# A change to a kernel

A Trainium2 kernel in Tile for eight cores. Each change is traced through the code before it is run; then its result is given, and at the end why.

## The inputs

From the reference program:

~~~python
D_MODEL = 1024
BATCH = 1
SEQ = 1024
DEPTH = 1
CHUNK = 64
Q_BLOCK = 128
EPS = 1e-6
CONV_CH = D_MODEL
CONV_WIDTH = 31
MLA_HEADS = 8
QK_NOPE = 128
QK_ROPE = 64
V_DIM = 128
Q_LORA = D_MODEL // 4
KV_LORA = D_MODEL // 4
ROPE_THETA = 10000.0
PEER_HEADS = 8
PEER_KEYS = 128
PEER_EXPERTS = PEER_KEYS * PEER_KEYS
PEER_QDIM = 256
PEER_TOPK = 16
TOKEN_BLOCK = 128
IN_SIZES = (CONV_CH, CONV_CH, Q_LORA, KV_LORA, QK_ROPE, D_MODEL, D_MODEL)
IN_COLS = sum(IN_SIZES)
IN_SPLITS = [int(i) for i in np.cumsum(IN_SIZES)[:-1]]
kernel_name = "hybrid_conformer_mla_peer_block"
_drawn_inputs = setup_float32
def setup_float32(seed: int = 0) -> dict:
    key = jax.random.key(0)
    ks = jax.random.split(key, 24)
    def nrm(k, shape, scale):
        return jax.random.normal(k, shape, dtype=jnp.float32) * scale
    def gain(k, shape):
        return 1.0 + nrm(k, shape, 0.02)
    L = DEPTH
    return {
        "x": nrm(ks[0], (BATCH, SEQ, D_MODEL), 1.0),
        "norm_mix_g": gain(ks[1], (L, D_MODEL)),
        "w_in": nrm(ks[2], (L, D_MODEL, IN_COLS), D_MODEL ** -0.5),
        "b_gate": nrm(ks[3], (L, 2, D_MODEL), 0.02),
        "conv_dw": nrm(ks[4], (L, CONV_WIDTH, CONV_CH), CONV_WIDTH ** -0.5),
        "conv_dw_b": nrm(ks[5], (L, CONV_CH), 0.02),
        "conv_ln_g": gain(ks[6], (L, CONV_CH)),
        "conv_ln_b": nrm(ks[7], (L, CONV_CH), 0.02),
        "conv_w_pw": nrm(ks[8], (L, CONV_CH, D_MODEL), CONV_CH ** -0.5),
        "q_norm_g": gain(ks[9], (L, Q_LORA)),
        "w_q_up": nrm(ks[10], (L, Q_LORA, MLA_HEADS * (QK_NOPE + QK_ROPE)), Q_LORA ** -0.5),
        "kv_norm_g": gain(ks[11], (L, KV_LORA)),
        "w_kv_up": nrm(ks[12], (L, KV_LORA, MLA_HEADS * (QK_NOPE + V_DIM)), KV_LORA ** -0.5),
        "mla_w_o": nrm(ks[13], (L, MLA_HEADS * V_DIM, D_MODEL), (MLA_HEADS * V_DIM) ** -0.5),
        "w_out": nrm(ks[14], (L, D_MODEL, D_MODEL), D_MODEL ** -0.5),
        "norm_ffn_g": gain(ks[15], (L, D_MODEL)),
        "peer_w_q": nrm(ks[16], (L, D_MODEL, PEER_HEADS * PEER_QDIM), D_MODEL ** -0.5),
        "peer_sub_keys": nrm(ks[17], (L, PEER_HEADS, 2, PEER_KEYS, PEER_QDIM // 2), (PEER_QDIM // 2) ** -0.5),
        "peer_u": nrm(ks[18], (L, PEER_EXPERTS, D_MODEL), D_MODEL ** -0.5),
        "peer_v": nrm(ks[19], (L, PEER_EXPERTS, D_MODEL), D_MODEL ** -0.5),
        "norm_final_g": gain(ks[20], (D_MODEL,)),
    }
def setup_float32(seed=0):
    import zlib
    import numpy as np
    out = dict(_drawn_inputs(seed))
    spreads = {}
    factors = {'norm_mix_g': 6.937,
     'b_gate': 8.0,
     'conv_dw_b': 4.627,
     'conv_ln_g': 7.296,
     'conv_ln_b': 8.0,
     'q_norm_g': 8.0,
     'kv_norm_g': 8.0,
     'norm_ffn_g': 8.0,
     'peer_w_q': 3.954,
     'peer_sub_keys': 3.959,
     'peer_u': 4.358,
     'peer_v': 3.944,
     'norm_final_g': 2.951}
    for name, (base, spread) in spreads.items():
        noise = np.random.default_rng([zlib.crc32(name.encode()), seed]).standard_normal(out[name].shape)
        drawn = base * np.exp(spread * noise) if base else spread * noise
        out[name] = __import__('jax').numpy.asarray(drawn.astype(out[name].dtype))
    for name, factor in factors.items():
        out[name] = (out[name] * factor).astype(out[name].dtype)
    return out
def setup_inputs():
    return {k: jnp.asarray(v).astype(jnp.bfloat16) for k, v in setup_float32(0).items()}
~~~

## The kernel

This version passes the check below. Parts that the changes do not touch are left out, as marked.

~~~python
import math
from contextlib import ExitStack
import numpy as np
import concourse.bass as bass
from concourse import mybir
from concourse.kernels.custom_comms.mesh import (
    tile_mesh_allgather_device,
    tile_mesh_alltoall_device,
    tile_mesh_einops_device,
)
F32 = mybir.dt.float32
F16 = mybir.dt.float16
BF = mybir.dt.bfloat16
I32 = mybir.dt.int32
U32 = mybir.dt.uint32
AF = mybir.ActivationFunctionType
OP = mybir.AluOpType
GROUPS = [list(range(8))]
EPS = 1e-6
SEQ = 1024
NCAND = 54
NPE = 17
NDV = 6
CAND = [(0, 1, 0, 16), (1, 1, 16, 8), (2, 2, 24, 5), (4, 4, 34, 3), (8, 8, 46, 1)]
def input_shard_spec():
    m = ("core_a", "core_b", "hbm")
    return {
        "x": (None, m, None),
        "conv_dw": (None, None, m),
        "conv_dw_b": (None, m),
        "w_q_up": (None, None, m),
        "w_kv_up": (None, None, m),
        "peer_u": (None, m, None),
        "peer_v": (None, m, None),
    }
def _tables():
    pos = np.arange(SEQ, dtype=np.float32)
    inv = np.float32(10000.0) ** (-np.arange(0, 64, 2, dtype=np.float32) / np.float32(64))
# ... lines 39 to 43 left out
    sel = np.zeros((128, 240), np.float32)
# ... lines 45 to 48 left out
def kernel(tc, ins, outs):
# ... lines 50 to 52 left out
    d_loc = nc.inline_tensor(loc_np, name="t_loc")
    d_ct = nc.inline_tensor(ct_np, name="t_ct")
    d_id = nc.inline_tensor(id_np, name="t_id")
    d_blk = nc.inline_tensor(np.tile(np.eye(32, dtype=np.float32), (4, 4)), name="t_blk")
    d_sel = nc.inline_tensor(sel_np, name="t_sel")
    pid = nc.partition_id()
    V, A, T, G, S = nc.vector, nc.scalar, nc.tensor, nc.gpsimd, nc.sync
    KB = 1024
    def bc(ap, shape):
        return ap.broadcast_to(shape)
    with ExitStack() as es:
        main = es.enter_context(tc.tile_pool(name="main", bufs=1))
        pers = es.enter_context(tc.tile_pool(name="pers", bufs=1))
        ps = es.enter_context(tc.tile_pool(name="ps", bufs=4, space=bass.MemoryType.PSUM))
        psb = es.enter_context(tc.tile_pool(name="psb", bufs=2, space=bass.MemoryType.PSUM))
        def at(off, shape, dt, name):
            return main.tile(shape, dt, name=name, offset=off)
        def mm1(name="mm"):
            return ps.tile([128, 512], F32, name=name, tag="mm")
        def mm1h(name="mmh", dt=F16):
            return ps.tile([128, 1024], dt, name=name, tag="mm")
        def mm2(name="big"):
            return psb.tile([128, 1024], F32, name=name, tag="big")
        early = es.enter_context(ExitStack())
        ep = early.enter_context(tc.tile_pool(name="ep", bufs=1))
        w_in = ins["w_in"][0]
        x = pers.tile([128, 1024], BF, name="x")
        S.dma_start(out=x[:], in_=ins["x"][0])
        gmix = at(84 * KB, [128, 1024], BF, "gmix")
        S.dma_start(out=gmix[:], in_=ins["norm_mix_g"][0:1, :].broadcast_to([128, 1024]))
        idf = pers.tile([128, 128], F32, name="idf")
        S.dma_start(out=idf[:], in_=d_id[:])
        wqkv = at(0, [128, 8, 576], BF, "wqkv")
        S.dma_start(out=wqkv[:], in_=w_in[:, 2048:2624].rearrange("(k p) c -> p k c", p=128))
        loc = at(13 * KB, [128, 128], F32, "loc")
        S.dma_start(out=loc[:], in_=d_loc[bass.ds(pid * 128, 128), :])
        gq = at(14 * KB, [128, 512], BF, "gq")
        S.dma_start(out=gq[:, 0:256], in_=ins["q_norm_g"][0:1, :].broadcast_to([128, 256]))
        S.dma_start(out=gq[:, 256:512], in_=ins["kv_norm_g"][0:1, :].broadcast_to([128, 256]))
# ... lines 92 to 97 left out
        npow = pers.tile([128, 2], F32, name="npow")
        V.memset(npow[:], -0.5)
        warm = pers.tile([128, 2], F32, name="warm")
        A.activation(out=warm[:], in_=npow[:], func=AF.Exp)
        onesf = pers.tile([128, 128], F32, name="onesf")
        V.memset(onesf[:], 1.0)
        onesm = pers.tile([128, 128], F16, name="onesm")
        V.memset(onesm[:], 1.0 / 1024)
        onesb = pers.tile([128, 2], BF, name="onesb")
        V.memset(onesb[:], 1.0 / 1024)
        u = ep.tile([128, 30 + SEQ], F16, name="u")
        V.memset(u[:, 0:30], 0.0)
        def rstd_of(pool, ss, n, name, w=1, sl=slice(0, 128), eng=None):
            r = pool.tile([128, w], F32, name=name)
            (G if eng is None else eng).tensor_scalar(out=r[sl], in0=ss, scalar1=1.0 / n, scalar2=EPS, op0=OP.mult, op1=OP.add)
            r2 = pool.tile([128, w], F32, name=name + "p")
            G.tensor_tensor(out=r2[sl], in0=r[sl], in1=npow[sl, 0:w], op=OP.pow)
            return r2
        wz = at(130 * KB, [128, 512], F16, "wz")
        V.memset(wz[:], 0.0)
        wps = mm1("wps")
        for _ in range(9):
            T.matmul(wps[:], wz[:, 0:128], wz[:], start=True, stop=True)
        wide = ep.tile([128, 1024], F32, name="wide")
        ss = ep.tile([128, 1], F32, name="ss")
        A.activation(out=wide[:], in_=x[:], func=AF.Square, accum_out=ss[:])
        rs = rstd_of(ep, ss[:], 1024, "rs0")
        idh = pers.tile([128, 128], F16, name="idh")
        idb = pers.tile([128, 128], BF, name="idb")
        A.copy(out=idh[:], in_=idf[:])
        A.copy(out=idb[:], in_=idf[:])
        n = ep.tile([128, 1024], F32, name="n", tag="wide2")
# ... lines 130 to 132 left out
        nhi = ep.tile([128, 8, 128], F16, name="nhi")
        nlo = ep.tile([128, 8, 128], F16, name="nlo", tag="nlo")
# ... lines 135 to 145 left out
        zqa, zqb = mm1("zqa"), mm1("zqb")
# ... lines 147 to 150 left out
        atm = ep.tile([128, 640], F32, name="atm", tag="wide2")
        agq = at(16 * KB, [128, 512], F16, "agq")
        agk = at(17 * KB, [128, 640], F16, "agk")
        aq = at(112 * KB, [128, 8, 4, 128], F16, "aq")
        ak = at(120 * KB, [128, 8, 5, 128], F16, "ak")
        ss2 = ep.tile([128, 2], F32, name="ss2")
        A.activation(out=wide[:, 0:256], in_=zqa[:, 0:256], func=AF.Square, accum_out=ss2[:, 0:1])
        rsq = rstd_of(ep, ss2[:, 0:1], 256, "rsq")
        V.scalar_tensor_tensor(out=atm[:, 0:256], in0=zqa[:, 0:256], scalar=rsq[:, 0:1], in1=gq[:, 0:256], op0=OP.mult, op1=OP.mult)
        A.activation(out=wide[:, 256:512], in_=zqb[:, 0:256], func=AF.Square, accum_out=ss2[:, 1:2])
        rsk = rstd_of(ep, ss2[:, 1:2], 256, "rsk")
        ra = at(15 * KB, [128, 64], F32, "ra")
        rb = at(15 * KB + 512, [128, 64], F32, "rb")
        V.tensor_tensor(out=ra[:], in0=zqb[:, 256:320], in1=loc[:, 0:64], op=OP.mult)
        V.tensor_tensor(out=rb[:, 0:32], in0=zqb[:, 288:320], in1=loc[:, 64:96], op=OP.mult)
        V.tensor_tensor(out=rb[:, 32:64], in0=zqb[:, 256:288], in1=loc[:, 96:128], op=OP.mult)
# ... lines 167 to 170 left out
        V.scalar_tensor_tensor(out=atm[:, 256:512], in0=zqb[:, 0:256], scalar=rsk[:, 0:1], in1=gq[:, 256:512], op0=OP.mult, op1=OP.mult)
# ... lines 172 to 174 left out
        A.copy(out=agq[:, 0:256], in_=aps[:, 0:256])
        V.tensor_tensor(out=agq[:, 256:512], in0=aps[:, 0:256], in1=agq[:, 0:256], op=OP.subtract)
# ... lines 177 to 182 left out
        A.copy(out=agk[:, 0:256], in_=aps2[:, 0:256])
        V.tensor_tensor(out=agk[:, 256:512], in0=aps2[:, 0:256], in1=agk[:, 0:256], op=OP.subtract)
        A.copy(out=agk[:, 512:640], in_=aps2[:, 256:384])
        V.tensor_tensor(out=agk[64:128, 512:640], in0=aps2[64:128, 256:384], in1=agk[64:128, 512:640], op=OP.subtract)
# ... lines 187 to 189 left out
        rows = ep.tile([128, 128], BF, name="rows")
        V.memset(rows[:], 0.0)
        V.tensor_copy(out=rows[0:64, 0:1], in_=agk[0:64, 639:640])
        wq = ep.tile([128, 2, 192], BF, name="wq")
        wkv = ep.tile([128, 2, 256], BF, name="wkv")
        for t_ in (wq[0:1, 0, 0:1], wkv[0:1, 0, 0:1], ct[0:1, 0:1]):
            V.tensor_copy(out=t_, in_=agk[64:65, 639:640])
        S.dma_start(out=wq[:], in_=ins["w_q_up"][0].rearrange("(k p) c -> p k c", p=128))
        S.dma_start(out=wkv[:], in_=ins["w_kv_up"][0].rearrange("(k p) c -> p k c", p=128))
        S.dma_start(out=rows[0:31, :], in_=ins["conv_dw"][0])
        S.dma_start(out=rows[31:32, :], in_=ins["conv_dw_b"][:, :])
        S.dma_start(out=rows[32:40, :], in_=ins["conv_ln_g"][0].rearrange("(k c) -> k c", k=8))
        S.dma_start(out=rows[40:48, :], in_=ins["conv_ln_b"][0].rearrange("(k c) -> k c", k=8))
        S.dma_start(out=rows[48:64, :], in_=ins["b_gate"][0].rearrange("a (k c) -> (a k) c", c=128))
        S.dma_start(out=ct[:], in_=d_ct[:])
        wq2 = ep.tile([128, 2, 128], BF, name="wq2")
        V.tensor_copy(out=wq2[:, :, 0:64], in_=wq[:, :, 128:192])
        V.tensor_scalar(out=wq2[:, :, 64:96], in0=wq[:, :, 160:192], scalar1=-1.0, scalar2=None, op0=OP.mult)
        V.tensor_copy(out=wq2[:, :, 96:128], in_=wq[:, :, 128:160])
        ksb = ep.tile([128, 16, 128], BF, name="ksb")
        uraw = [at((64 + 8 * b) * KB, [128, 4, 1024], BF, f"uraw{b}") for b in range(4)]
        wg = [at((32 + 8 * b) * KB, [128, 8, 512], BF, f"wg{b}") for b in range(4)]
        gffn = pers.tile([128, 1024], BF, name="gffn")
        sel = pers.tile([128, 240], F16, name="sel")
        blk = pers.tile([128, 128], F32, name="blk")
        gfin = pers.tile([128, 256], BF, name="gfin")
        for t_ in [t[0:1, 0, 0:1] for t in wg] + [gffn[0:1, 0:1], blk[0:1, 0:1], sel[0:1, 0:1]] + [gfin[32 * q : 32 * q + 1, 0:1] for q in range(4)] + [t[0:1, 0, 0:1] for t in uraw]:
            V.tensor_copy(out=t_, in_=ak[0:1, 0, 0, 0:1]) if t_.shape[0] == 1 else None
        for b in range(4):
            S.dma_start(out=wg[b][:], in_=w_in[:, 2624 + 512 * b : 3136 + 512 * b].rearrange("(k p) c -> p k c", p=128))
        for b in range(4):
            S.dma_start(out=uraw[b][:], in_=ins["peer_u"][0, b * 512 : (b + 1) * 512, :].rearrange("(i p) d -> p i d", p=128))
# ... lines 222 to 232 left out
        for hf in range(2):
            tb = ep.tile([128, 512], F32, name="tb", tag="wide")
            A.activation(out=tb[:], in_=pab[hf, 1][:], func=AF.Tanh, scale=0.5)
            V.scalar_tensor_tensor(
                out=u[:, 30 + hf * 512 : 30 + (hf + 1) * 512], in0=tb[:], scalar=1.0, in1=pab[hf, 0][:], op0=OP.add, op1=OP.mult
            )
        tp = mm1h("tp", BF)
        T.transpose(tp[:, 0:128], rows[:], idb[:])
        dwT = ep.tile([128, 31], F32, name="dwT")
        V.tensor_scalar(out=dwT[:], in0=tp[:, 0:31], scalar1=0.5, scalar2=None, op0=OP.mult)
        vec = ep.tile([128, 17], F32, name="vec")
        V.tensor_copy(out=vec[:], in_=tp[:, 31:48])
# ... lines 245 to 252 left out
        accd = at(105 * KB, [128, 1024], F32, "accd")
        def side_taps():
            nd = NPE + NDV
            for j in range(nd, 31):
# ... lines 257 to 271 left out
            G.tensor_tensor(out=accp[:], in0=accp[:], in1=accd[:], op=OP.add)
        def two_pass(dst, lhs_of, src_of):
            first = True
            for k in range(2):
                for lo in range(2):
                    T.matmul(dst, lhs_of(k), src_of(k, lo), start=first, stop=(k == 1 and lo == 1))
                    first = False
        qk = at(132 * KB, [128, 2, 2, 1024], F16, "qk")
        qr = ep.tile([128, 2, 1024], F16, name="qr")
        v = ep.tile([128, 8, 128], F16, name="v")
        qa = ep.tile([128, 1024], F32, name="qa", tag="wide")
        qb = ep.tile([64, 1024], F32, name="qb", tag="wide2")
        p_ = mm2("qrp")
        for hf in range(2):
# ... lines 286 to 288 left out
            )
        V.tensor_tensor(out=qa[:], in0=p_[:], in1=ct[:], op=OP.mult)
        for which, (w, src) in enumerate(((wq, aq), (wkv, ak))):
            p_ = mm2("qkp")
            for hf in range(2):
                two_pass(
                    p_[:, hf * 512 : (hf + 1) * 512], lambda k: w[:, k, 0:128],
                    lambda k, lo: src[:, hf * 4 : hf * 4 + 4, k + 2 * lo, :],
                )
            A.copy(out=qk[:, which, 0, :], in_=p_[:])
            V.tensor_tensor(out=qk[:, which, 1, :], in0=p_[:], in1=qk[:, which, 0, :], op=OP.subtract)
            if which == 0:
                V.tensor_tensor(out=qb[:], in0=qa[0:64, :], in1=qa[64:128, :], op=OP.add)
                A.copy(out=qr[0:64, 0, :], in_=qb[:])
                V.tensor_tensor(out=qr[0:64, 1, :], in0=qb[:], in1=qr[0:64, 0, :], op=OP.subtract)
# ... lines 304 to 314 left out
        wpq = [at((64 + 8 * b) * KB, [128, 8, 512], BF, f"wpq{b}") for b in range(4)]
        def load_wpq(b):
            S.dma_start(out=wpq[b][:], in_=ins["peer_w_q"][0, :, b * 512 : b * 512 + 512].rearrange("(k p) c -> p k c", p=128))
        ys = ep.tile([128, 8, 128], F16, name="ys")
        yr = ep.tile([128, 8, 128], F16, name="yr")
        thg = ep.tile([128, 16, 128], F16, name="thg")
        UT = [at(i * 2 * KB, [128, 8, 128], BF, f"UT{i}") for i in range(16)]
        def f_conv():
            cps = [mm1("cp"), mm1("cp")]
            for j in range(NPE):
                for hf in range(2):
                    T.matmul(cps[hf][:], diag[:, j, :], u[:, hf * 512 + j : hf * 512 + j + 512], start=(j == 0), stop=(j == NPE - 1))
                    yield
            for hf in range(2):
                V.tensor_tensor(
                    out=ys[:, hf * 4 : hf * 4 + 4, :].rearrange("p r t -> p (r t)"), in0=cps[hf][:],
                    in1=accp[:, hf * 512 : hf * 512 + 512], op=OP.add,
                )
            tile_mesh_alltoall_device(tc, yr[:], ys[:], replica_groups=GROUPS, stream="b")
        keyT = pers.tile([128, 16, 128], BF, name="keyT")
        def f_keys():
            for b in range(2):
                kp = mm1h("kp", BF)
                for j in range(8):
                    T.transpose(kp[:, j * 128 : (j + 1) * 128], ksb[:, b * 8 + j, :], idb[:])
                A.copy(out=keyT[:, b * 8 : b * 8 + 8, :].rearrange("p a t -> p (a t)"), in_=kp[:])
                yield
        def f_gates():
            for m4 in range(4):
                gp = mm1("gp")
                for j in range(4):
# ... lines 346 to 356 left out
                    yield
        def f_ut():
            for i in range(12):
                ur = uraw[i // 4][:, i % 4, :]
                up = mm1h("up", BF)
                for k in range(8):
                    T.transpose(up[:, k * 128 : (k + 1) * 128], ur[:, k * 128 : (k + 1) * 128], idb[:])
                    if k == 3:
                        yield
                (A.copy if i % 2 else V.tensor_copy)(out=UT[i][:].rearrange("p k e -> p (k e)"), in_=up[:])
                yield
        ysl = ep.tile([128, 8, 128], F16, name="ysl", tag="nlo")
        def f_ln():
# ... lines 370 to 372 left out
            yc = ep.tile([128, 8, 128], F32, name="yc", tag="wide")
            V.tensor_tensor(out=yc[:], in0=yr[:], in1=bc(mup[:, 0:128].unsqueeze(1), [128, 8, 128]), op=OP.subtract)
            ysq = ep.tile([128, 8, 128], BF, name="ysq", tag="ys")
# ... lines 376 to 382 left out
            for k in range(8):
                T.matmul(vap[:, 0:1], ysq[:, k, :], onesb[:, 0:1], start=(k == 0), stop=(k == 7))
            vr = rstd_of(ep, vap[:, 0:1], 1.0, "vr", eng=V)
            dr = ep.tile([128, 128], F32, name="dr")
            V.tensor_scalar(out=dr[:], in0=idf[:], scalar1=vr[:, 0:1], scalar2=None, op0=OP.mult)
            yield
            vbp = mm1("vbp")
# ... lines 390 to 395 left out
            yt = ep.tile([128, 8, 128], F32, name="yt", tag="wide2")
# ... lines 397 to 399 left out
        def f_all():
# ... lines 401 to 411 left out
            for _ in gates:
                yield
                cnt += 1
                if cnt == 5:
                    for _z in conv:
                        pass
                if cnt in (17, 23, 27):
# ... lines 419 to 426 left out
        gens = [f_all()]
        def fill(cnt):
            while cnt > 0 and gens:
                try:
                    next(gens[0])
                    cnt -= 1
                except StopIteration:
                    gens.pop(0)
        osend = ep.tile([128, 8, 128], F16, name="osend")
        scale = 1.0 / math.sqrt(192.0)
        stt = {}
        def scores(i):
            L = (i + 1) * 128
# ... lines 440 to 452 left out
            mx = ep.tile([128, 1], F32, name="mx", bufs=2)
            V.reduce_max(out=mx[:], in_=sp[:, 0:L], axis=mybir.AxisListType.X)
            nm = ep.tile([128, 1], F32, name="nm", bufs=2)
            V.tensor_scalar(out=nm[:], in0=mx[:], scalar1=-scale, scalar2=None, op0=OP.mult)
            pe = ep.tile([128, 1024], F16, name="pe", bufs=2)
            sm = ep.tile([128, 1], F32, name="sm", bufs=2)
            A.activation(out=pe[:, 0:L], in_=sp[:, 0:L], func=AF.Exp, bias=nm[:, 0:1], scale=scale, accum_out=sm[:])
            rc = ep.tile([128, 1], F32, name="rc", bufs=2)
# ... lines 461 to 463 left out
        def transposes(i):
            L = (i + 1) * 128
            pe = stt[i]
            tpp = mm1h("tpp")
            for b in range(i + 1):
                T.transpose(tpp[:, b * 128 : (b + 1) * 128], pe[:, b * 128 : (b + 1) * 128], idh[:])
            pT = ep.tile([128, 1024], F16, name="pT", bufs=2)
            V.tensor_copy(out=pT[:, 0:L], in_=tpp[:, 0:L])
            stt[i] = pT
        def pv(i):
            pT = stt[i]
            ot = mm1("ot")
            for b in range(i + 1):
                T.matmul(ot[:, 0:128], v[:, b, :], pT[:, b * 128 : (b + 1) * 128], start=(b == 0), stop=(b == i))
            A.copy(out=osend[:, i, :], in_=ot[:, 0:128])
# ... lines 479 to 488 left out
        orv = ep.tile([128, 8, 128], F16, name="orv")
        tile_mesh_alltoall_device(tc, orv[:], osend[:], replica_groups=GROUPS, stream="a")
        fill(1000)
        for b in range(3):
            G.tensor_copy(out=wpq[b][0:1, 0, 0:1], in_=orv[0:1, 0, 0:1])
            load_wpq(b)
        S.dma_start(out=gffn[:], in_=ins["norm_ffn_g"][0:1, :].broadcast_to([128, 1024]))
        mg = ep.tile([128, 8, 128], F16, name="mg", tag="yr")
        t0_ = ep.tile([128, 1024], F32, name="br0", tag="wide")
        t1_ = ep.tile([128, 1024], F32, name="br1", tag="wide2")
        for t_, j, w, src in ((t0_, 0, lambda k: wpw[:, k], ysl), (t1_, 1, lambda k: wo[k // 4][:, k % 4], orv)):
# ... lines 500 to 521 left out
        for b in range(2):
            ub = psb.tile([128, 2, 8, 128], BF, name="ub", tag="big")
# ... lines 524 to 528 left out
        h = pers.tile([128, 1024], F32, name="h")
        wide2_ = ep.tile([128, 1024], F32, name="wide2_", tag="wide")
        hss2 = pers.tile([128, 2], F32, name="hss2")
        hss = pers.tile([128, 1], F32, name="hss")
        hg = ep.tile([128, 1024], F32, name="hg", tag="wide2")
        for b in range(2):
            cs = slice(b * 512, b * 512 + 512)
            V.scalar_tensor_tensor(out=h[:, cs], in0=hps[b][:], scalar=0.5, in1=x[:, cs], op0=OP.mult, op1=OP.add)
            A.activation(out=wide2_[:, cs], in_=h[:, cs], func=AF.Square, accum_out=hss2[:, b : b + 1])
            (V if b else G).tensor_tensor(out=hg[:, cs], in0=h[:, cs], in1=gffn[:, cs], op=OP.mult)
        G.tensor_tensor(out=hss[:], in0=hss2[:, 0:1], in1=hss2[:, 1:2], op=OP.add)
        rs3 = rstd_of(pers, hss[:], 1024, "rs3")
        xn = ep.tile([128, 1024], F16, name="xn", tag="osend")
        V.tensor_scalar(out=xn[:], in0=hg[:], scalar1=rs3[:, 0:1], scalar2=None, op0=OP.mult)
        fill(1000)
        xp = mm1h("xp")
        xnT = pers.tile([128, 8, 128], F16, name="xnT")
        for k in range(8):
            T.transpose(xp[:, k * 128 : (k + 1) * 128], xn[:, k * 128 : (k + 1) * 128], idh[:])
        V.tensor_copy(out=xnT[:].rearrange("p k t -> p (k t)"), in_=xp[:])
        for i in range(12, 16):
            (A.copy if i % 2 else V.tensor_copy)(out=UT[i][:], in_=ubs[(i - 12) // 2][:, i % 2])
        early.close()
        late = es.enter_context(ExitStack())
        lp = late.enter_context(tc.tile_pool(name="lp", bufs=1))
# ... lines 554 to 573 left out
        V.tensor_copy(out=Vt[0:1, 0, 0:1], in_=xa[0:1, 0, 0:1])
        S.dma_start(out=Vt[:], in_=ins["peer_v"][0].rearrange("(i p) d -> p i d", p=128))
        for q in range(4):
            S.dma_start(
                out=gfin[32 * q : 32 * q + 32, :],
                in_=ins["norm_final_g"][q * 256 : q * 256 + 256].rearrange("(o c) -> o c", o=1).broadcast_to([32, 256]),
            )
        S.dma_start(out=sel[:], in_=d_sel[:])
        S.dma_start(out=blk[:], in_=d_blk[:])
        iit = lp.tile([128, 128, 16], F16, name="iit")
        G.iota(out=iit[:], pattern=[[1, 128], [0, 16]], base=0, channel_multiplier=0, allow_small_or_imprecise_dtypes=True)
        Hg = [lp.tile([128, 8, 128], F16, name=f"Hg{i}") for i in range(16)]
        def u_tile(i):
            p_ = mm2("hu")
            for hf in range(2):
                for k in range(8):
                    T.matmul(
                        p_[:, hf * 512 : (hf + 1) * 512], UT[i][:, k, :], xa[:, hf * 4 : hf * 4 + 4, k * 128 : (k + 1) * 128],
                        start=(k == 0), stop=(k == 7),
                    )
            A.activation(out=Hg[i][:].rearrange("p r t -> p (r t)"), in_=p_[:], func=AF.Gelu_apprx_tanh)
        u_tile(0)
        tv = lp.tile([128, 16, 16], F32, name="tv")
        ti = lp.tile([128, 16, 16], U32, name="ti")
        for j in range(16):
            V.max(out=tv[:, j, 0:8], in_=sc[:, j, :])
            V.max_index(out=ti[:, j, 0:8], in_max=tv[:, j, 0:8], in_values=sc[:, j, :])
            s2 = lp.tile([128, 128], F32, name="s2", bufs=2)
# ... lines 602 to 604 left out
        tf = lp.tile([128, 16, 16], F32, name="tf")
        V.tensor_copy(out=tf[:], in_=ti[:])
        tvr = tv[:].rearrange("p (h c) k -> p h c k", c=2)
        tfr = tf[:].rearrange("p (h c) k -> p h c k", c=2)
        t1 = lp.tile([128, 8, 16], F32, name="t1")
        V.tensor_scalar(out=t1[:], in0=tfr[:, :, 0, :], scalar1=128.0, scalar2=None, op0=OP.mult)
        cand = at(88 * KB + 0, [128, 8, NCAND], F32, "cand")
        code = at(88 * KB + 1792, [128, 8, NCAND], F32, "code")
        for (r0, nr, c0, w) in CAND:
            sh = [128, 8, nr, w]
            def view(t):
                return t[:, :, c0 : c0 + nr * w].rearrange("p h (a b) -> p h a b", a=nr)
            V.tensor_tensor(
# ... lines 618 to 622 left out
        qn = lp.tile([128, NCAND], F32, name="qn")
        G.iota(out=qn[:], pattern=[[-1, NCAND]], base=NCAND, channel_multiplier=0, allow_small_or_imprecise_dtypes=True)
        qn8 = bc(qn[:].unsqueeze(1), [128, 8, NCAND])
        V.scalar_tensor_tensor(out=code[:], in0=qn8, scalar=16384.0, in1=code[:], op0=OP.mult, op1=OP.add)
        th = lp.tile([128, 8, 16], F32, name="th")
        def top16(dst, src, nm):
            for hh in range(8):
                V.max(out=dst[:, hh, 0:8], in_=src[:, hh, :])
                c2 = lp.tile([128, NCAND], F32, name="c2", bufs=2)
                V.match_replace(out=c2[:], in_to_replace=dst[:, hh, 0:8], in_values=src[:, hh, :], imm_value=-3.0e38)
                V.max(out=dst[:, hh, 8:16], in_=c2[:])
# ... lines 634 to 636 left out
        V.tensor_tensor(out=msk[:], in0=cand[:], in1=bc(th[:, :, 15:16], csh), op=OP.is_ge)
        ex = at(88 * KB + 5376, [128, 8, NCAND], F32, "ex")
        V.tensor_tensor(out=ex[:], in0=cand[:], in1=bc(th[:, :, 0:1], csh), op=OP.subtract)
        for i in range(1, 5):
            u_tile(i)
        A.activation(out=ex[:], in_=ex[:], func=AF.Exp)
        V.tensor_tensor(out=code[:], in0=code[:], in1=msk[:], op=OP.mult)
        V.tensor_tensor(out=ex[:], in0=ex[:], in1=qn8, op=OP.add)
        V.tensor_tensor(out=ex[:], in0=ex[:], in1=msk[:], op=OP.mult)
        c16 = lp.tile([128, 8, 16], F32, name="c16")
        e16 = lp.tile([128, 8, 16], F32, name="e16")
        top16(c16, code, "b")
        top16(e16, ex, "c")
        ci = lp.tile([128, 8, 16], I32, name="ci")
        V.tensor_copy(out=ci[:], in_=c16[:])
        cj = lp.tile([128, 3, 8, 16], I32, name="cj")
        V.tensor_scalar(out=cj[:, 0], in0=ci[:], scalar1=7, scalar2=127, op0=OP.logical_shift_right, op1=OP.bitwise_and)
        V.tensor_scalar(out=cj[:, 1], in0=ci[:], scalar1=127, scalar2=None, op0=OP.bitwise_and)
        V.tensor_scalar(out=cj[:, 2], in0=ci[:], scalar1=14, scalar2=None, op0=OP.logical_shift_right)
        cf = lp.tile([128, 3, 8, 16], F32, name="cf")
        V.tensor_copy(out=cf[:], in_=cj[:])
        V.tensor_tensor(out=e16[:], in0=e16[:], in1=cf[:, 2], op=OP.subtract)
        zs = lp.tile([128, 8], F32, name="zs")
        V.reduce_sum(out=zs[:], in_=e16[:], axis=mybir.AxisListType.X)
        V.reciprocal(out=zs[:], in_=zs[:])
        V.tensor_tensor(out=cf[:, 2], in0=e16[:], in1=bc(zs[:].unsqueeze(2), [128, 8, 16]), op=OP.mult)
# ... lines 663 to 667 left out
        cT = lp.tile([128, 3, 128], F16, name="cT")
        V.tensor_copy(out=cT[:].rearrange("p a t -> p (a t)"), in_=cp_[:, 0:384])
# ... lines 670 to 673 left out
        Gs = [at((96 + 8 * b) * KB, [128, 128, 32], F16, f"Gs{b}") for b in range(2)]
        def g_chunk(g):
            c, s = g // 2, g % 2
            ts = slice(g * 16, g * 16 + 16)
            sh = [128, 128, 16]
            V.tensor_tensor(out=o1t[:], in0=iit[:], in1=bc(cT[:, 0, ts].unsqueeze(1), sh), op=OP.is_equal)
            V.tensor_tensor(out=ogt[:], in0=o1t[:], in1=bc(cT[:, 2, ts].unsqueeze(1), sh), op=OP.mult)
            V.tensor_tensor(out=o2t[:], in0=iit[:], in1=bc(cT[:, 1, ts].unsqueeze(1), sh), op=OP.is_equal)
            for t4 in range(4):
                gp = mm1("gg")
                for tt in range(4):
                    t = t4 * 4 + tt
                    T.matmul(gp[:, tt * 128 : (tt + 1) * 128], o2t[:, :, t], ogt[:, :, t], start=True, stop=True)
                o = s * 16 + t4 * 4
                A.copy(
                    out=Gs[c % 2][:, :, o : o + 4].rearrange("p i t -> p t i"),
                    in_=gp[:].rearrange("p (t i) -> p t i", t=4),
                )
            if s == 1:
                tile_mesh_alltoall_device(
                    tc, Gr[c][:], Gs[c % 2][:].rearrange("p (s i) t -> p s (i t)", s=8), replica_groups=GROUPS, stream="b"
                )
# ... lines 696 to 699 left out
        oas = [at((96 + 4 * c) * KB, [128, 8, 256], BF, f"oa{c}") for c in range(4)]
        obs = [at(29 * KB + 512 * b, [128, 256], BF, f"ob{b}") for b in range(2)]
        fsq = at(28 * KB, [128, 256], F32, "fsq")
        hq = at(24 * KB, [128, 4, 256], F32, "hq")
        for c in range(4):
            for q in range(4):
                S.dma_start(
                    out=hq[32 * q : 32 * q + 32, c, :], in_=h[32 * c : 32 * c + 32, q * 256 : q * 256 + 256]
                )
        pos_ = [at((16 + 2 * b) * KB, [128, 1024], F16, f"po{b}") for b in range(2)]
        rrs = [at((20 + 2 * b) * KB, [128, 1024], F16, f"rr{b}") for b in range(2)]
        out_v = out[0].rearrange("(r c t) (q f) -> c q t r f", r=8, c=4, q=4)
        fin = {}
        def v_group(m):
            c, mm = m // 2, m % 2
            po = pos_[mm]
            for hf in range(2):
                vp_ = mm1("vo")
                for i in range(16):
                    T.matmul(vp_[:], Ac[c % 2][:, i, mm, :], Vt[:, i, hf * 512 : (hf + 1) * 512], start=(i == 0), stop=(i == 15))
                (V.tensor_copy if hf else A.copy)(out=po[:, hf * 512 : (hf + 1) * 512], in_=vp_[:])
            tile_mesh_einops_device(
                tc, rrs[mm][:], po[:], rearrange="R (S p) f -> S (R p) f", sizes={"S": 8}, replica_groups=GROUPS, stream="a"
            )
        def f_group(m):
            c, mm = m // 2, m % 2
            if mm == 0:
                fin[c] = mm2("fin")
            for q in range(4):
                w = 2 * q + mm
                T.matmul(
                    fin[c][:, 0:256], sel[:, 112 - 16 * w : 240 - 16 * w], rrs[mm][:, q * 256 : q * 256 + 256],
                    start=(mm == 0 and q == 0), stop=(mm == 1 and q == 3),
                )
        def finish(c):
            fss = lp.tile([128, 1], F32, name=f"fss{c}")
            V.tensor_tensor(out=hq[:, c, :], in0=fin[c][:, 0:256], in1=hq[:, c, :], op=OP.add)
            A.activation(out=fsq[:], in_=hq[:, c, :], func=AF.Square, accum_out=fss[:])
            T.matmul(fin[c][:, 512:513], blk[:], fss[:], start=True, stop=True)
            rs4 = rstd_of(lp, fin[c][:, 512:513], 1024, f"rs4{c}", eng=V)
            ob = obs[c % 2]
            V.scalar_tensor_tensor(out=ob[:], in0=hq[:, c, :], scalar=rs4[:, 0:1], in1=gfin[:], op0=OP.mult, op1=OP.mult)
            tile_mesh_allgather_device(tc, oas[c][:], ob[:], "R p f -> S p R f", replica_groups=GROUPS, stream="b")
            for q in range(4):
                S.dma_start(out=out_v[c, q], in_=oas[c][32 * q : 32 * q + 32])
        for c in range(4):
# ... lines 746 to 752 left out
            for mm in range(2):
                m = c * 2 + mm
                v_group(m)
                if m > 0:
                    f_group(m - 1)
                    if mm == 0:
                        finish(c - 1)
        f_group(7)
        finish(3)
~~~

## The check

Each version is built for the chip and then run in the instruction-level simulator with its race detector on. The run must end, and the outputs must be finite and agree with the reference within bounds. A version can fail by a data race, a semaphore race, a deadlock, NaN or inf, wrong values, a read of memory that it has not written, or a refusal by the build. The simulator fills memory that was never written with NaN and refuses most reads of bytes that still belong to an earlier tile. Tile gives a tile its slot at its first write; tiles of one tag take their slots in the order in which the code first writes them, while other ready work may be reordered; a deadlock over slots is found when the kernel is built.

## Change 1, to the kernel above

~~~diff
--- before.py
+++ after.py
@@ -19,7 +19,7 @@
 EPS = 1e-6
 SEQ = 1024
 NCAND = 54
-NPE = 17
+NPE = 15
 NDV = 6
 CAND = [(0, 1, 0, 16), (1, 1, 16, 8), (2, 2, 24, 5), (4, 4, 34, 3), (8, 8, 46, 1)]
 def input_shard_spec():
@@ -54,6 +54,7 @@
     d_ct = nc.inline_tensor(ct_np, name="t_ct")
     d_id = nc.inline_tensor(id_np, name="t_id")
     d_blk = nc.inline_tensor(np.tile(np.eye(32, dtype=np.float32), (4, 4)), name="t_blk")
+    d_blkl = nc.inline_tensor(np.tile(np.eye(16, dtype=np.float32), (8, 4)), name="t_blkl")
     d_sel = nc.inline_tensor(sel_np, name="t_sel")
     pid = nc.partition_id()
     V, A, T, G, S = nc.vector, nc.scalar, nc.tensor, nc.gpsimd, nc.sync
@@ -95,10 +96,9 @@
                 out=wab[:, j],
                 in_=w_in[:, bass.ds(pid * 128 + j * 1024, 128)].rearrange("(k p) c -> p k c", p=128),
             )
-        npow = pers.tile([128, 2], F32, name="npow")
-        V.memset(npow[:], -0.5)
         warm = pers.tile([128, 2], F32, name="warm")
-        A.activation(out=warm[:], in_=npow[:], func=AF.Exp)
+        V.memset(warm[:], 0.0)
+        A.activation(out=warm[:], in_=warm[:], func=AF.Exp)
         onesf = pers.tile([128, 128], F32, name="onesf")
         V.memset(onesf[:], 1.0)
         onesm = pers.tile([128, 128], F16, name="onesm")
@@ -107,11 +107,9 @@
         V.memset(onesb[:], 1.0 / 1024)
         u = ep.tile([128, 30 + SEQ], F16, name="u")
         V.memset(u[:, 0:30], 0.0)
-        def rstd_of(pool, ss, n, name, w=1, sl=slice(0, 128), eng=None):
-            r = pool.tile([128, w], F32, name=name)
-            (G if eng is None else eng).tensor_scalar(out=r[sl], in0=ss, scalar1=1.0 / n, scalar2=EPS, op0=OP.mult, op1=OP.add)
-            r2 = pool.tile([128, w], F32, name=name + "p")
-            G.tensor_tensor(out=r2[sl], in0=r[sl], in1=npow[sl, 0:w], op=OP.pow)
+        def rstd_of(pool, mean, name, eps=EPS):
+            r2 = pool.tile([128, 1], F32, name=name)
+            G.tensor_scalar(out=r2[:], in0=mean, scalar1=eps, scalar2=-0.5, op0=OP.add, op1=OP.pow)
             return r2
         wz = at(130 * KB, [128, 512], F16, "wz")
         V.memset(wz[:], 0.0)
@@ -120,8 +118,8 @@
             T.matmul(wps[:], wz[:, 0:128], wz[:], start=True, stop=True)
         wide = ep.tile([128, 1024], F32, name="wide")
         ss = ep.tile([128, 1], F32, name="ss")
-        A.activation(out=wide[:], in_=x[:], func=AF.Square, accum_out=ss[:])
-        rs = rstd_of(ep, ss[:], 1024, "rs0")
+        A.activation(out=wide[:], in_=x[:], func=AF.Square, scale=1.0 / 32, accum_out=ss[:])
+        rs = rstd_of(ep, ss[:], "rs0")
         idh = pers.tile([128, 128], F16, name="idh")
         idb = pers.tile([128, 128], BF, name="idb")
         A.copy(out=idh[:], in_=idf[:])
@@ -154,11 +152,11 @@
         aq = at(112 * KB, [128, 8, 4, 128], F16, "aq")
         ak = at(120 * KB, [128, 8, 5, 128], F16, "ak")
         ss2 = ep.tile([128, 2], F32, name="ss2")
-        A.activation(out=wide[:, 0:256], in_=zqa[:, 0:256], func=AF.Square, accum_out=ss2[:, 0:1])
-        rsq = rstd_of(ep, ss2[:, 0:1], 256, "rsq")
+        A.activation(out=wide[:, 0:256], in_=zqa[:, 0:256], func=AF.Square, scale=1.0 / 16, accum_out=ss2[:, 0:1])
+        rsq = rstd_of(ep, ss2[:, 0:1], "rsq")
         V.scalar_tensor_tensor(out=atm[:, 0:256], in0=zqa[:, 0:256], scalar=rsq[:, 0:1], in1=gq[:, 0:256], op0=OP.mult, op1=OP.mult)
-        A.activation(out=wide[:, 256:512], in_=zqb[:, 0:256], func=AF.Square, accum_out=ss2[:, 1:2])
-        rsk = rstd_of(ep, ss2[:, 1:2], 256, "rsk")
+        A.activation(out=wide[:, 256:512], in_=zqb[:, 0:256], func=AF.Square, scale=1.0 / 16, accum_out=ss2[:, 1:2])
+        rsk = rstd_of(ep, ss2[:, 1:2], "rsk")
         ra = at(15 * KB, [128, 64], F32, "ra")
         rb = at(15 * KB + 512, [128, 64], F32, "rb")
         V.tensor_tensor(out=ra[:], in0=zqb[:, 256:320], in1=loc[:, 0:64], op=OP.mult)
@@ -189,11 +187,11 @@
         )
         rows = ep.tile([128, 128], BF, name="rows")
         V.memset(rows[:], 0.0)
-        V.tensor_copy(out=rows[0:64, 0:1], in_=agk[0:64, 639:640])
+        V.tensor_copy(out=rows[0:64, 0:1], in_=nlo[0:64, 7, 0:1])
         wq = ep.tile([128, 2, 192], BF, name="wq")
         wkv = ep.tile([128, 2, 256], BF, name="wkv")
         for t_ in (wq[0:1, 0, 0:1], wkv[0:1, 0, 0:1], ct[0:1, 0:1]):
-            V.tensor_copy(out=t_, in_=agk[64:65, 639:640])
+            V.tensor_copy(out=t_, in_=nlo[0:1, 7, 0:1])
         S.dma_start(out=wq[:], in_=ins["w_q_up"][0].rearrange("(k p) c -> p k c", p=128))
         S.dma_start(out=wkv[:], in_=ins["w_kv_up"][0].rearrange("(k p) c -> p k c", p=128))
         S.dma_start(out=rows[0:31, :], in_=ins["conv_dw"][0])
@@ -212,8 +210,10 @@
         gffn = pers.tile([128, 1024], BF, name="gffn")
         sel = pers.tile([128, 240], F16, name="sel")
         blk = pers.tile([128, 128], F32, name="blk")
+        blkl = pers.tile([128, 64], F32, name="blkl")
+        gfl = pers.tile([128, 256], BF, name="gfl")
         gfin = pers.tile([128, 256], BF, name="gfin")
-        for t_ in [t[0:1, 0, 0:1] for t in wg] + [gffn[0:1, 0:1], blk[0:1, 0:1], sel[0:1, 0:1]] + [gfin[32 * q : 32 * q + 1, 0:1] for q in range(4)] + [t[0:1, 0, 0:1] for t in uraw]:
+        for t_ in [t[0:1, 0, 0:1] for t in wg] + [gffn[0:1, 0:1], blk[0:1, 0:1], blkl[0:1, 0:1], sel[0:1, 0:1]] + [gfin[32 * q : 32 * q + 1, 0:1] for q in range(4)] + [t[0:1, 0, 0:1] for t in uraw]:
             V.tensor_copy(out=t_, in_=ak[0:1, 0, 0, 0:1]) if t_.shape[0] == 1 else None
         for b in range(4):
             S.dma_start(out=wg[b][:], in_=w_in[:, 2624 + 512 * b : 3136 + 512 * b].rearrange("(k p) c -> p k c", p=128))
@@ -236,7 +236,7 @@
             V.scalar_tensor_tensor(
                 out=u[:, 30 + hf * 512 : 30 + (hf + 1) * 512], in0=tb[:], scalar=1.0, in1=pab[hf, 0][:], op0=OP.add, op1=OP.mult
             )
-        tp = mm1h("tp", BF)
+        tp = psb.tile([128, 2048], BF, name="tp", tag="big")
         T.transpose(tp[:, 0:128], rows[:], idb[:])
         dwT = ep.tile([128, 31], F32, name="dwT")
         V.tensor_scalar(out=dwT[:], in0=tp[:, 0:31], scalar1=0.5, scalar2=None, op0=OP.mult)
@@ -289,14 +289,12 @@
             )
         V.tensor_tensor(out=qa[:], in0=p_[:], in1=ct[:], op=OP.mult)
         for which, (w, src) in enumerate(((wq, aq), (wkv, ak))):
-            p_ = mm2("qkp")
             for hf in range(2):
-                two_pass(
-                    p_[:, hf * 512 : (hf + 1) * 512], lambda k: w[:, k, 0:128],
-                    lambda k, lo: src[:, hf * 4 : hf * 4 + 4, k + 2 * lo, :],
-                )
-            A.copy(out=qk[:, which, 0, :], in_=p_[:])
-            V.tensor_tensor(out=qk[:, which, 1, :], in0=p_[:], in1=qk[:, which, 0, :], op=OP.subtract)
+                p_ = mm1("qkp")
+                two_pass(p_[:], lambda k: w[:, k, 0:128], lambda k, lo: src[:, hf * 4 : hf * 4 + 4, k + 2 * lo, :])
+                cs = slice(hf * 512, hf * 512 + 512)
+                A.copy(out=qk[:, which, 0, cs], in_=p_[:])
+                V.tensor_tensor(out=qk[:, which, 1, cs], in0=p_[:], in1=qk[:, which, 0, cs], op=OP.subtract)
             if which == 0:
                 V.tensor_tensor(out=qb[:], in0=qa[0:64, :], in1=qa[64:128, :], op=OP.add)
                 A.copy(out=qr[0:64, 0, :], in_=qb[:])
@@ -382,7 +380,9 @@
             vap = mm1("vap")
             for k in range(8):
                 T.matmul(vap[:, 0:1], ysq[:, k, :], onesb[:, 0:1], start=(k == 0), stop=(k == 7))
-            vr = rstd_of(ep, vap[:, 0:1], 1.0, "vr", eng=V)
+            vam = ep.tile([128, 1], F32, name="vam")
+            V.tensor_copy(out=vam[:], in_=vap[:, 0:1])
+            vr = rstd_of(ep, vam[:], "vr")
             dr = ep.tile([128, 128], F32, name="dr")
             V.tensor_scalar(out=dr[:], in0=idf[:], scalar1=vr[:, 0:1], scalar2=None, op0=OP.mult)
             yield
@@ -412,10 +412,10 @@
             for _ in gates:
                 yield
                 cnt += 1
-                if cnt == 5:
+                if cnt == 7:
                     for _z in conv:
                         pass
-                if cnt in (17, 23, 27):
+                if cnt in (16, 25, 31):
                     next(ln)
             for w_, src_ in ((wo, "mla_w_o"), (wout, "w_out")):
                 for b in range(2):
@@ -490,7 +490,8 @@
         tile_mesh_alltoall_device(tc, orv[:], osend[:], replica_groups=GROUPS, stream="a")
         fill(1000)
         for b in range(3):
-            G.tensor_copy(out=wpq[b][0:1, 0, 0:1], in_=orv[0:1, 0, 0:1])
+            if b == 2:
+                G.tensor_copy(out=wpq[b][0:1, 0, 0:1], in_=orv[0:1, 0, 0:1])
             load_wpq(b)
         S.dma_start(out=gffn[:], in_=ins["norm_ffn_g"][0:1, :].broadcast_to([128, 1024]))
         mg = ep.tile([128, 8, 128], F16, name="mg", tag="yr")
@@ -534,18 +535,21 @@
         for b in range(2):
             cs = slice(b * 512, b * 512 + 512)
             V.scalar_tensor_tensor(out=h[:, cs], in0=hps[b][:], scalar=0.5, in1=x[:, cs], op0=OP.mult, op1=OP.add)
-            A.activation(out=wide2_[:, cs], in_=h[:, cs], func=AF.Square, accum_out=hss2[:, b : b + 1])
+            A.activation(out=wide2_[:, cs], in_=h[:, cs], func=AF.Square, scale=1.0 / 32, accum_out=hss2[:, b : b + 1])
             (V if b else G).tensor_tensor(out=hg[:, cs], in0=h[:, cs], in1=gffn[:, cs], op=OP.mult)
-        G.tensor_tensor(out=hss[:], in0=hss2[:, 0:1], in1=hss2[:, 1:2], op=OP.add)
-        rs3 = rstd_of(pers, hss[:], 1024, "rs3")
+        V.tensor_scalar(out=hss[:], in0=hss2[:, 0:1], scalar1=EPS, scalar2=None, op0=OP.add)
+        rs3 = rstd_of(pers, hss2[:, 1:2], "rs3", eps=hss[:, 0:1])
         xn = ep.tile([128, 1024], F16, name="xn", tag="osend")
-        V.tensor_scalar(out=xn[:], in0=hg[:], scalar1=rs3[:, 0:1], scalar2=None, op0=OP.mult)
+        for b in range(2):
+            cs = slice(b * 512, b * 512 + 512)
+            V.tensor_scalar(out=xn[:, cs], in0=hg[:, cs], scalar1=rs3[:, 0:1], scalar2=None, op0=OP.mult)
         fill(1000)
-        xp = mm1h("xp")
         xnT = pers.tile([128, 8, 128], F16, name="xnT")
-        for k in range(8):
-            T.transpose(xp[:, k * 128 : (k + 1) * 128], xn[:, k * 128 : (k + 1) * 128], idh[:])
-        V.tensor_copy(out=xnT[:].rearrange("p k t -> p (k t)"), in_=xp[:])
+        for b in range(2):
+            xp = mm1h("xp")
+            for k in range(4):
+                T.transpose(xp[:, k * 128 : (k + 1) * 128], xn[:, (b * 4 + k) * 128 : (b * 4 + k + 1) * 128], idh[:])
+            (A.copy if b else V.tensor_copy)(out=xnT[:, b * 4 : b * 4 + 4, :].rearrange("p k t -> p (k t)"), in_=xp[:, 0:512])
         for i in range(12, 16):
             (A.copy if i % 2 else V.tensor_copy)(out=UT[i][:], in_=ubs[(i - 12) // 2][:, i % 2])
         early.close()
@@ -578,8 +582,13 @@
                 out=gfin[32 * q : 32 * q + 32, :],
                 in_=ins["norm_final_g"][q * 256 : q * 256 + 256].rearrange("(o c) -> o c", o=1).broadcast_to([32, 256]),
             )
+            S.dma_start(
+                out=gfl[16 * q : 16 * q + 16, :],
+                in_=ins["norm_final_g"][q * 256 : q * 256 + 256].rearrange("(o c) -> o c", o=1).broadcast_to([16, 256]),
+            )
+        S.dma_start(out=blk[:], in_=d_blk[:])
+        S.dma_start(out=blkl[:], in_=d_blkl[:])
         S.dma_start(out=sel[:], in_=d_sel[:])
-        S.dma_start(out=blk[:], in_=d_blk[:])
         iit = lp.tile([128, 128, 16], F16, name="iit")
         G.iota(out=iit[:], pattern=[[1, 128], [0, 16]], base=0, channel_multiplier=0, allow_small_or_imprecise_dtypes=True)
         Hg = [lp.tile([128, 8, 128], F16, name=f"Hg{i}") for i in range(16)]
@@ -697,18 +706,22 @@
             g_chunk(i - 8)
             u_tile(i)
         Ac = [at(8 * b * KB, [128, 16, 2, 128], F16, f"Ac{b}") for b in range(2)]
-        oas = [at((96 + 4 * c) * KB, [128, 8, 256], BF, f"oa{c}") for c in range(4)]
+        oas = [at((96 + 4 * c) * KB, [128, 8, 256], BF, f"oa{c}") for c in range(3)]
+        oas += [at((108 + 4 * c) * KB, [64, 8, 256], BF, f"oa{3 + c}") for c in range(2)]
         obs = [at(29 * KB + 512 * b, [128, 256], BF, f"ob{b}") for b in range(2)]
         fsq = at(28 * KB, [128, 256], F32, "fsq")
-        hq = at(24 * KB, [128, 4, 256], F32, "hq")
-        for c in range(4):
-            for q in range(4):
-                S.dma_start(
-                    out=hq[32 * q : 32 * q + 32, c, :], in_=h[32 * c : 32 * c + 32, q * 256 : q * 256 + 256]
-                )
+        hq = at(24 * KB, [128, 3, 256], F32, "hq")
+        hl = at(27 * KB, [64, 256], F32, "hl0"), at(30 * KB, [64, 256], F32, "hl1")
+        for q in range(4):
+            fs = slice(q * 256, q * 256 + 256)
+            for c in range(3):
+                S.dma_start(out=hq[32 * q : 32 * q + 32, c, :], in_=h[32 * c : 32 * c + 32, fs])
+            for c in range(2):
+                S.dma_start(out=hl[c][16 * q : 16 * q + 16, :], in_=h[96 + 16 * c : 112 + 16 * c, fs])
         pos_ = [at((16 + 2 * b) * KB, [128, 1024], F16, f"po{b}") for b in range(2)]
         rrs = [at((20 + 2 * b) * KB, [128, 1024], F16, f"rr{b}") for b in range(2)]
         out_v = out[0].rearrange("(r c t) (q f) -> c q t r f", r=8, c=4, q=4)
+        out_l = out[0].rearrange("(r m t) (q f) -> m q t r f", r=8, m=8, q=4)
         fin = {}
         def v_group(m):
             c, mm = m // 2, m % 2
@@ -723,25 +736,37 @@
             )
         def f_group(m):
             c, mm = m // 2, m % 2
-            if mm == 0:
-                fin[c] = mm2("fin")
+            if mm == 0 or c == 3:
+                fin[m if c == 3 else c] = mm2("fin")
             for q in range(4):
-                w = 2 * q + mm
+                if c < 3:
+                    w, np_ = 2 * q + mm, 128
+                    first, last = mm == 0 and q == 0, mm == 1 and q == 3
+                else:
+                    w, np_ = q, 128
+                    first, last = q == 0, q == 3
                 T.matmul(
-                    fin[c][:, 0:256], sel[:, 112 - 16 * w : 240 - 16 * w], rrs[mm][:, q * 256 : q * 256 + 256],
-                    start=(mm == 0 and q == 0), stop=(mm == 1 and q == 3),
+                    fin[m if c == 3 else c][:, 0:256], sel[:, 112 - 16 * w : 240 - 16 * w], rrs[mm][:, q * 256 : q * 256 + 256],
+                    start=first, stop=last,
                 )
-        def finish(c):
-            fss = lp.tile([128, 1], F32, name=f"fss{c}")
-            V.tensor_tensor(out=hq[:, c, :], in0=fin[c][:, 0:256], in1=hq[:, c, :], op=OP.add)
-            A.activation(out=fsq[:], in_=hq[:, c, :], func=AF.Square, accum_out=fss[:])
-            T.matmul(fin[c][:, 512:513], blk[:], fss[:], start=True, stop=True)
-            rs4 = rstd_of(lp, fin[c][:, 512:513], 1024, f"rs4{c}", eng=V)
-            ob = obs[c % 2]
-            V.scalar_tensor_tensor(out=ob[:], in0=hq[:, c, :], scalar=rs4[:, 0:1], in1=gfin[:], op0=OP.mult, op1=OP.mult)
-            tile_mesh_allgather_device(tc, oas[c][:], ob[:], "R p f -> S p R f", replica_groups=GROUPS, stream="b")
+        def finish(key, hv, np_, bl, gf, oa, o_v, st):
+            fss = lp.tile([128, 1], F32, name=f"fss{key}")
+            V.tensor_tensor(out=hv, in0=fin[key][0:np_, 0:256], in1=hv, op=OP.add)
+            A.activation(out=fsq[0:np_], in_=hv, func=AF.Square, scale=1.0 / 32, accum_out=fss[0:np_])
+            T.matmul(fin[key][0:np_, 512:513], bl, fss[0:np_], start=True, stop=True)
+            fsm = lp.tile([128, 1], F32, name=f"fsm{key}")
+            A.copy(out=fsm[0:np_], in_=fin[key][0:np_, 512:513])
+            rs4 = lp.tile([128, 1], F32, name=f"rs4{key}")
+            G.tensor_scalar(out=rs4[0:np_], in0=fsm[0:np_], scalar1=EPS, scalar2=-0.5, op0=OP.add, op1=OP.pow)
+            ob = obs[key % 2]
+            V.scalar_tensor_tensor(out=ob[0:np_], in0=hv, scalar=rs4[0:np_, 0:1], in1=gf, op0=OP.mult, op1=OP.mult)
+            tile_mesh_allgather_device(tc, oa[:], ob[0:np_], "R p f -> S p R f", replica_groups=GROUPS, stream="b")
             for q in range(4):
-                S.dma_start(out=out_v[c, q], in_=oas[c][32 * q : 32 * q + 32])
+                S.dma_start(out=o_v[q], in_=oa[st * q : st * q + st])
+        def finish_q(c):
+            finish(c, hq[:, c, :], 128, blk[:], gfin[:], oas[c], out_v[c], 32)
+        def finish_l(m):
+            finish(m, hl[m - 6][:], 64, blkl[0:64, :], gfl[0:64, :], oas[m - 3], out_l[m], 16)
         for c in range(4):
             for i in range(16):
                 V.tensor_tensor(
@@ -755,7 +780,9 @@
                 v_group(m)
                 if m > 0:
                     f_group(m - 1)
-                    if mm == 0:
-                        finish(c - 1)
+                    if m - 1 == 6:
+                        finish_l(6)
+                    elif mm == 0:
+                        finish_q(c - 1)
         f_group(7)
-        finish(3)
+        finish_l(7)
~~~

### Trace

1. The diff in order.
- NPE 17 to 15: taps on `cps` versus side taps.
- `d_blkl`: new [128, 64] constant.
- `npow` removed; `warm` becomes its own Exp input.
- `rstd_of`: one G `tensor_scalar` with add and pow; callers scale inside Square.
- Markers for `rows`, `wq`, `wkv`, `ct` read `nlo` instead of `agk`.
- `blkl`, `gfl` added to `pers`; a `blkl` marker added.
- `tp` moves from tag "mm" to "big".
- `qkp` becomes one "mm" bank per half.
- `vam` carries the variance to SBUF.
- `f_all`: counts 5 to 7, and 17/23/27 to 16/25/31.
- Markers of `wpq[0]`, `wpq[1]` removed.
- `hss`/`rs3` reshaped; `xn` and `xp` split in halves.
- `gfl`, `blk`, `blkl`, `sel` loads.
- Tail: the last chunk c=3 becomes groups m=6 and m=7 of 64 partitions, with `hl`, `oas[3..4]`, `out_l`, `finish`.

2. NPE. `f_conv` runs j=0..14, with start at j=0 and stop at j=14. Side taps start at `nd = NPE + NDV` = 21 and run to 30. The code for the six NDV taps and the size of `diag` are left out; the visible names follow the constant, so 15+6+10 = 31 taps.

3. Does each new rstd keep its value? Squares with scale 1/32 sum x²/1024; with 1/16 over 256 columns they sum x²/256. These are the means that 1/n gave. Then (mean + 1e-6)^-0.5 follows. Every visible caller uses the new signature, and the visible code no longer names `npow`. Calls in left-out lines cannot be seen.

4. Does G now read PSUM, which the Trainium skill's PSUM page forbids? `ss`, `ss2` and `hss2` are SBUF accumulators. `vap` goes through `V.tensor_copy(out=vam[:], ...)`, and `fin` through `A.copy(out=fsm[0:np_], ...)`. No G operand is in PSUM. pow on G was already used as a tensor-tensor operation; the skill does not say whether the scalar form differs.

5. `rs3`: `hss` = `hss2[:,0]`+EPS on V, then G computes (`hss2[:,1]`+`hss`)^-0.5 with a [128,1] fp32 pointer scalar and an immediate. The sum is the same as before. V writes `hss` before G reads it, and Tile orders that cross-engine dependency.

6. `warm`: memset 0, then Exp in place; finite, and written first.

7. Markers: `nlo[0:64, 7, 0:1]` and `nlo[0:1, 7, 0:1]` are read before `ysl` takes tag "nlo". `nlo` itself is written in left-out lines and feeds the projection earlier. The loads may now start sooner; where `ct` lies is left out, but its declaration did not change. Input and output partitions start at 0, where the old one read partition 64.

8. PSUM. `tp` [128, 2048] BF is 4096 bytes, exactly the "big" slot of 1024 fp32. The ps pool has 4 banks and psb 2×2, so all 8 remain allocated as before. `tp` is written before `qrp` in code order and its visible readers `dwT` and `vec` need nothing later. `qkp`: four "mm" tiles of 512 fp32, one bank each, each read by A and V before reuse; `qk[:, which, 0:2, cs]` is covered by cs 0:512 and 512:1024. The lambdas run inside the call, so no late binding.

9. Could the new counts in `f_all` strand the LN stage? Conv is drained at 7, before the first `next(ln)` at 16, so `yr` is sent before it is read. The third call needs 31 yields from the gates. The gate loop has 16 inner trips, and the old count 27 needs more than one yield per trip; the body is left out, so this rests on an unseen line. On slots, conv holds two "mm" tiles and a gate one, leaving one for short-lived `tpp` or `ot`, whose consumers precede later allocations. No visible cycle.

10. `wpq[0]` at 64–72 KB and `wpq[1]` at 72–80 KB overlie `uraw[0]`, `uraw[1]`. The removed G copy waited for `orv` and for the release of `uraw`. The DMA is now the first write, so it waits for the release of `uraw`, whose readers are the `f_ut` transposes issued by the `fill` calls above. The values never depended on the marker. No reader is passed.

11. `xn` halves cover 0:512 and 512:1024. Trip b=0 transposes columns 0–511, b=1 512–1023; each copies 512 columns to `xnT[:, 4b:4b+4, :]`. All eight blocks are written.

12. Constants. `blkl` is tile(eye(16),(8,4)) = [128, 64]. `gfl` receives rows 16q..16q+15 for q=0..3, that is 0–63, the only rows read. `blkl` is fully loaded before use. `blkl` and `gfl` add 256+512 bytes to `pers`; the total cannot be formed.

13. Tail memory. `hq` 24–27 KB, `hl0` 27–28, `fsq` 28–29, `obs` 29–30, `hl1` 30–31. `rrs` ends at 24. `hl1` lies on `UT[15]` (30–32 KB), last read by `u_tile(15)`, issued earlier; the write waits for that release, and that tile needs nothing from the new loads. `oas`: 96, 100, 104, 108, 112 KB, 4 KB each. Does 112–116 KB hold a live tile? `aq` is early; late tenants such as `Gr` may be there, with placement left out. `oas[4]` is first written by the last gather, after all chunk work in code order, so an overlap waits instead of corrupting.

14. Tail loop. m=1: `f_group(0)` opens `fin[0]`. m=2: `f_group(1)`, `finish_q(0)`. m=4: `finish_q(1)`. m=6: `f_group(5)`, `finish_q(2)`. m=7: m−1 is 6, so `fin[6]` is opened and `finish_l(6)` runs. Then `f_group(7)`, `finish_l(7)`. Five finishes, and no chunk twice. Two "big" slots suffice, as each `fin` is consumed at once.

15. Selection for m=6: w=q, window `sel[:, 112-16q : 240-16q]`, q=3 gives 64:192, within 240. The old use put w at partitions 16w, so output lands on 16q..16q+15, rows 0–63. start at q=0, stop at q=3. `hl[0]` rows 16q come from `h[96:112]`, `hl[1]` from `h[112:128]`; both match tokens 16m. The norm matmul is [64,64] by [64,1] into column 512, the second bank; `blkl` sums equal p mod 16, the four quarters of one token.

16. Output and reuse. `out_l` row = 128r+16m+t: m=6 gives 96–111, m=7 gives 112–127, completing `out_v[0..2]` (0–95). `oas[m-3]` is 3 and 4. `obs`: keys 0,1,2,6,7 use 0,1,0,0,1. Key 6 overwrites the buffer of key 2; could that race with the gather's read? The gather is given `ob` as a tile operand, so the write waits for its reader. The gather on 64 partitions has matching shapes [64, 8, 256] and [64, 256]; its internals are not printed.

17. Weighing: no certain fault appears on the printed lines. The riskiest new access is `hl1` with `oas[4]` on formerly occupied bytes, closed by the earlier issue of `u_tile(15)` and of all the chunk work. Remaining doubts are the unseen gate yield count and pow in the scalar form on G. The forecast is a pass.

Verdict before the run: it passes the check (chance of passing: 79 in 100).

### Result

The version was refused by the build.

~~~text
AssertionError: tensor_scalar on nc.gpsimd: op0=add and op1=pow must each be one of bypass, add, subtract, mult, max, min, is_equal, is_gt, is_ge, is_le, is_lt, the Pool engine's TENSOR_SCALAR op set (neuron-cc: NCC_IXCG966 "Instruction engine check failed (Pool)"; a bit-vector op pair is a Vector-engine-only form there, NCC_IBIR766). not_equal and the bit-vector ops run on nc.vector.tensor_scalar; divide, pow, mod and abs_max on neither engine's tensor_scalar
~~~

## Trying a fix

The message refuses a tensor_scalar on nc.gpsimd with op0=add and op1=pow: pow is not in the listed Pool set, and the message says neither engine's tensor_scalar takes it. Change 1 brings this pair in through the new `rstd_of`, in `G.tensor_scalar(out=r2[:], in0=mean, scalar1=eps, scalar2=-0.5, op0=OP.add, op1=OP.pow)`, first called for `rs0`. The same pair stands in `finish`, for `rs4`. Before the change pow ran as a G `tensor_tensor` against `npow`, filled with -0.5, which the passing kernel built; the change removed that tile. A repair has to supply the exponent as a tensor again and leave tensor_scalar only the addition. Moving the pair to V would be refused too. The folded scales in Square, and the eps pointer for `rs3`, can stay.

~~~diff
--- before.py
+++ after.py
@@ -97,4 +97,6 @@
                 in_=w_in[:, bass.ds(pid * 128 + j * 1024, 128)].rearrange("(k p) c -> p k c", p=128),
             )
+        npow = pers.tile([128, 1], F32, name="npow")
+        V.memset(npow[:], -0.5)
         warm = pers.tile([128, 2], F32, name="warm")
         V.memset(warm[:], 0.0)
@@ -110,5 +112,6 @@
         def rstd_of(pool, mean, name, eps=EPS):
             r2 = pool.tile([128, 1], F32, name=name)
-            G.tensor_scalar(out=r2[:], in0=mean, scalar1=eps, scalar2=-0.5, op0=OP.add, op1=OP.pow)
+            G.tensor_scalar(out=r2[:], in0=mean, scalar1=eps, scalar2=None, op0=OP.add)
+            G.tensor_tensor(out=r2[:], in0=r2[:], in1=npow[:], op=OP.pow)
             return r2
         wz = at(130 * KB, [128, 512], F16, "wz")
@@ -758,5 +761,6 @@
             A.copy(out=fsm[0:np_], in_=fin[key][0:np_, 512:513])
             rs4 = lp.tile([128, 1], F32, name=f"rs4{key}")
-            G.tensor_scalar(out=rs4[0:np_], in0=fsm[0:np_], scalar1=EPS, scalar2=-0.5, op0=OP.add, op1=OP.pow)
+            G.tensor_scalar(out=rs4[0:np_], in0=fsm[0:np_], scalar1=EPS, scalar2=None, op0=OP.add)
+            G.tensor_tensor(out=rs4[0:np_], in0=rs4[0:np_], in1=npow[0:np_], op=OP.pow)
             ob = obs[key % 2]
             V.scalar_tensor_tensor(out=ob[0:np_], in0=hv, scalar=rs4[0:np_, 0:1], in1=gf, op0=OP.mult, op1=OP.mult)
~~~

Both printed places now add with a permitted operation and raise to -0.5 with the tensor form that already passed. The in-place second step reads and writes the same element, and Tile orders it after the first. Only `npow` adds space, one small tile in `pers`; the total with `blkl` and `gfl` cannot be formed. The build stopped early, so the tail's 64-partition gather, the `oas[4]` bytes and the new `f_all` counts remain untested and could hide a second fault. Chance of passing: 77 in 100.

The patched version passed the check.

The run confirms that the split into an add-only `tensor_scalar` and a `tensor_tensor` power is accepted, and that the tail, the space and the `f_all` counts pass with it; the patched version was not run on a chip. The patch cures the fault for the check. It gives up the fusion: each reciprocal root printed here takes two Pool instructions, and `npow` is back. In the kernel before the change the roots `vr` and `rs4` took their addition on V and only the power on G. The try said that a repair has to supply the exponent as a tensor. That is one repair, not the only one: the Trainium skill's page on ScalarE gives VectorE's reciprocal followed by a `Sqrt` ACTIVATE for a reciprocal root, which needs no pow; it was not tried here. The two split places were not run singly.

## Why change 1 failed

The deciding rule is the Pool engine's op set for `tensor_scalar`, which the build's message states: the set belongs to the instruction form on its engine, and every op of the instruction has to be in it. Before the change the old `rstd_of` kept within it. Its `tensor_scalar` held only mult and add, and the power was a separate `G.tensor_tensor(... in1=npow[sl, 0:w], op=OP.pow)`.

On a chip. The build refuses this version, so no program exists and nothing reaches a chip.

The trace in hindsight. Step 4 left the deciding question open. It reached the right instruction, then leaned on "pow on G was already used as a tensor-tensor operation". That is true, but the forecast of a pass then rested on an op legal in one instruction form being legal in another. The printed code offered a warning: the old `rstd_of` kept a whole `npow` tile of -0.5 to feed a `tensor_tensor` power, where an immediate would have been simpler had it been legal, and the diff deleted exactly that.

Steps 3 and 5 checked the value of the fused form but not whether Pool accepts it. Step 17 listed the scalar pow as a doubt yet ranked `hl1` and `oas[4]` as the riskiest access; the patched version kept both and passed.

Step 14 says each `fin` "is consumed at once". `fin[0]` opens at m=1, receives its second half at m=2 and only then is finished; two slots still suffice.

To carry over. When a change puts an op into a `tensor_scalar`, fused or alone, check it against that instruction's op set on that engine; pow passing in a Pool `tensor_tensor` does not make it legal in `tensor_scalar`.
